# A change to a kernel

A Trainium2 kernel in raw Bass. Each change is traced through the code before it is run; then its result is given, and at the end why.

## The inputs

From the reference program:

~~~python
D_MODEL = 1024
BATCH = 1
SEQ = 256
DEPTH = 2
GRID_W = 64
CTX_LEN = 256
N_MIXERS = 2
N_RET_LAYERS = (DEPTH + 1) // 2
N_DIFF_LAYERS = DEPTH // 2
RET_HEADS = 4
RET_DK = D_MODEL // RET_HEADS
RET_DV = 2 * RET_DK
RET_CHUNK = 128
RET_IN = 2 * RET_HEADS * RET_DK + 3 * RET_HEADS * RET_DV
DIFF_HEADS = 8
DIFF_D = D_MODEL // (2 * DIFF_HEADS)
DIFF_Q_BLOCK = 128
FFN_HIDDEN = ((8 * D_MODEL // 3 + 127) // 128) * 128
CONV_W = 3
ROPE_BASE = 10000.0
EPS = 1e-6
DEPTH_2 = 1
HEAD_DIM = 64
N_HEADS_A = 8
N_HEADS_B = 8
D_A = N_HEADS_A * HEAD_DIM
D_B = N_HEADS_B * HEAD_DIM
N_IDX_HEADS = 8
IDX_DIM = 64
D_RNN = 512
N_RNN_BLOCKS = 8
RNN_BLOCK = D_RNN // N_RNN_BLOCKS
CONV_WIDTH = 4
LRU_C = 8.0
D_FF = 4 * D_MODEL
MOBA_BLOCK = 256
MOBA_TOPK = 3
DSA_MAX_TOPK = 256
Q_BLOCK = 128
N_BUCKETS = 32
MAX_DISTANCE = 128
N_BRANCHES = 3
N_ATTN_HEADS = N_HEADS_A + N_HEADS_B
NEG = -1e30
D_IN = sum(IN_SPLITS)
IN_OFFSETS = tuple(int(o) for o in np.cumsum(IN_SPLITS)[:-1])
def setup_inputs(seed=0):
    out = dict(first_inputs(seed))
    for name, value in second_inputs(seed + 1).items():
        if name != "x":
            out[name + "_2"] = value
    return out
def setup_inputs(seed=0):
    import zlib
    import numpy as np
    out = dict(_drawn_inputs(seed))
    spreads = {}
    factors = {'diff_lq1': 2.963,
     'diff_lk1': 4.29,
     'diff_lq2': 2.922,
     'diff_lk2': 3.953,
     'ffn_conv_b': 5.168,
     'b_r_2': 8.0,
     'b_i_2': 4.522}
    for name, (base, spread) in spreads.items():
        noise = np.random.default_rng([zlib.crc32(name.encode()), seed]).standard_normal(out[name].shape)
        drawn = base * np.exp(spread * noise) if base else spread * noise
        out[name] = __import__('jax').numpy.asarray(drawn.astype(out[name].dtype))
    for name, factor in factors.items():
        out[name] = (out[name] * factor).astype(out[name].dtype)
    return out
~~~

## The kernel

This version passes the check below. Parts that the changes do not touch are left out, as marked.

~~~python
import math
from contextlib import ExitStack
import numpy as np
import concourse.bass as bass
from concourse import mybir
ALU = mybir.AluOpType
ACT = mybir.ActivationFunctionType
AX = mybir.AxisListType
F32 = mybir.dt.float32
F32R = mybir.dt.float32r
BF16 = mybir.dt.bfloat16
P = 128
D = 1024
KD = D // P
SEQ, CTX = 256, 256
# ... lines 16 to 26 left out
MH = 4 * D
# ... lines 28 to 40 left out
    half = width // 2
# ... lines 42 to 141 left out
def ds(i, n):
    return slice(i, i + n) if isinstance(i, int) else bass.ds(i, n)
def build(nc, a, out):
    ctx = ExitStack()
    with ctx:
# ... lines 147 to 150 left out
        mods = nc.dram_tensor("mods", (2, 2, 6 * D), F32, kind="Internal").ap()
# ... lines 152 to 155 left out
        uh = sb("uh", [P, KD, TOK], F32R)
        ul = sb("ul", [P, KD, TOK], F32R)
        ah = sb("ah", [P, SLOTS, TOK], F32R)
        al = sb("al", [P, SLOTS, TOK], F32R)
        c32 = sb("cvec", [P, KD, 32])
        picks = sb("pick", [P, 76])
        res = sb("res", [P, 4, D])
        res0 = nc.sbuf_base - 16 * D
        junk = sb("junk", [P, D], BF16)
# ... lines 165 to 185 left out
        ps = ctx.enter_context(nc.psum_tensor("ps", [P, 8, 512], F32))
# ... lines 187 to 217 left out
        kmask = kret[:, 1024:1280].rearrange("p (a b) -> p a b", a=2)
        kcos = kret[:, 1280:1792].rearrange("p (a b) -> p a b", a=2)
        ksin = kret[:, 1792:2304].rearrange("p (a b) -> p a b", a=2)
        xn = area(8, 4, D)
        ptmp = area(0, 4, 512)
        gb = area(44, 2, D)
        gn = area(52, D)
        ytmp = area(60, 2, D)
        aring = area(71, 2, UNIT)
        rows_a, xt = [area(8 + 4 * t, D) for t in range(4)], area(24, KD, TOK)
        first = [area(kb, UNIT) for kb in (0, 4, 40, 44, 54, 58, 71, 75)]
        norm_b = (area(60, KD, SEQ), [area(kb, D) for kb in (32, 36, 0, 4)])
        gated_rows = [area(40, D), area(56, D)]
        sums = [area(24, 2, D)] * 7 + [area(36, 2, D)] * 3
        pick, rows8 = picks[:, 0:4], picks[:, 4:12]
        select = picks[:, 12:76].rearrange("p (c m) -> p c m", c=2)
        grow, gate_cols = adas[0:16, 1, P:2 * P], adas[:, 1, 0:16]
        hid = area(0, FT, TOK)
        hid2 = area(0, FT, SEQ)
        hid3 = area(0, MT, SEQ)
        lin = area(60, 2, 2, TOK)
        low_parts, low_half = area(24, 2, 4, SEQ), area(60, 2, 4, SEQ)
        ah8, al8 = (v[:, :, :].rearrange("p j (k n) -> p (j k) n", k=2) for v in (ah, al))
        dqk = area(0, 4, 512)
        drot = area(8, 2, 512)
        dqh, dkh, dql, dkl = (split_area(name, kb, n).rearrange("p (h n) -> p h n", h=2)
                              for name, kb, n in (("dqh", 12, 2 * SEQ), ("dkh", 14, 2 * TOK), ("dql", 71, 2 * SEQ), ("dkl", 73, 2 * TOK)))
        dvs = [area(18, 4, 256), area(40, 4, 256)]
        dpr = area(22, 2, 4, TOK)
        dpt = area(60, 2, 4, SEQ)
        dy = area(38, 2, 2, P)
        dcos = kdif[:, 0:128].rearrange("p (a b) -> p a b", a=2)
        dsin = kdif[:, 128:256].rearrange("p (a b) -> p a b", a=2)
        qkt5 = area(0, 5, 4, SEQ)
        zt = area(20, 2, 4, SEQ)
        kwt = area(28, SEQ)
        kit = area(29, SEQ)
        wiw = area(30, 2, 8)
        maskb = area(31, 2, SEQ)
        wk = area(33, 2, SEQ)
        causal = area(35, 2, SEQ)
        xcv = area(37, 4, SEQ)
        gy = area(41, 4, SEQ)
        rt, it = area(0, 4, SEQ), area(4, 4, SEQ)
        la, lt = area(8, 4, SEQ), area(12, 4, SEQ)
        xcp = area(63, 4, SEQ)
        wri = rows[:, 0:4, :].rearrange("p (z b) (c n) -> p z (b c) n", z=2, n=64)
        lg = area(51, 2, 6 * SEQ)
        pts = area(45, 6 * SEQ)
        rl = area(71, 8, SEQ)
        rl0 = area(51, 8, P)
        gates3 = [area(kb, 2, 2, 512) for kb in (71, 63, 20)]
        mg, mt = area(0, 4, 512), area(8, 4, 512)
        vab = res[:, 2:4, :].rearrange("p a (b c) -> p (a b) c", b=2)
        hot, tab = area(50, 384)[0:33], area(52, 16)[0:33]
        zst = rows[0:16, 0:3, :].rearrange("p a n -> p (a n)")
        fout = area(44, 2, D)
        def conv_col(n, k):
            return fcol[:, ds(k + 16, 1)] if n == TOK else fcol2[:, ds(k, 1)]
        def mcols(k, c0, n):
            return mcol[:, layer[0], k, c0:c0 + n]
        layer = [0]
        main, side = 0, 4
        def normed_out(hb, f):
            c = (f // 2 % 2) * SEQ
            return ps[:, hb + 2 * (f % 2) + f // 4, c:c + SEQ]
        def pair_of(u, q):
            return u[:, 2 * q:2 * q + 2, 0:SEQ]
        def low_pair_of(u, q):
            return u[:, 2 * q:2 * q + 2, SEQ:TOK]
        normed = ptmp.rearrange("p b (c n) -> p (b c) n", c=2)
# ... lines 289 to 295 stand in the diff
            return 0 if (h, t) == ((1, 1) if i == LAST else (1, 0)) else 2
        def score_base(i, h, t, heads_q, heads_v):
            return heads_q if (i, h, t) == (LAST, 0, 0) else heads_v + score_bank(i, h, t)
        LAST = DH // 2 - 1
        def turned_bank(i, h):
            return h if i == LAST else 0
        def shares(i, o, n=1):
            c = (72 if i == LAST else 56) + o
            return st[:, c:c + n]
        def first_unit(j):
            o = (j % 2) * UNIT
            return first_h[:, j * UNIT:(j + 1) * UNIT], first_l[j // 2][:, o:o + UNIT]
        def ahead_unit(j):
            o = (j % 2) * UNIT
            return ahead_h[:, j * UNIT:(j + 1) * UNIT], ahead_l[j // 2][:, o:o + UNIT]
        def value_bank(i, h):
            return 2 + h if i == LAST else h
        def tiles_of(nt, part):
            return range(part * nt // 2, (part + 1) * nt // 2)
        raw_loaded = [sem(f"raw_loaded{j}") for j in range(SLOTS)]
        first_loaded = [sem(f"first_loaded{j}") for j in range(8)]
        xt_act, xt_vec = sem("xt_act"), sem("xt_vec")
        rows_in = (sem("x_in"), sem("ctx_in"))
        hi_done = sem("hi_done")
        lo_done = sem("lo_done")
        ak_hi, ak_lo = sem("ak_hi"), sem("ak_lo")
        unit_used = sem("unit_used")
        turned = sem("turned")
        act_evac = sem("act_evac")
        emptied = sem("emptied")
        act_own = sem("act_own")
        vec_own = sem("vec_own")
        ident_loaded, const_loaded = sem("ident_loaded"), sem("const_loaded")
        kdif_loaded = sem("kdif_loaded")
        const_set = sem("const_set")
        rows_loaded = [sem(f"rows_loaded{n}") for n in range(5)]
        cols_ready = sem("cols_ready")
        cvec_ready, pick_loaded = sem("cvec_ready"), sem("pick_loaded")
        ada_loaded = [sem("ada_loaded0"), sem("ada_loaded1")]
        ada_used, ada_kept = sem("ada_used"), sem("ada_kept")
        ada_turned, ada_taken = sem("ada_turned"), sem("ada_taken")
        row_rms, xn_ready = sem("row_rms"), sem("xn_ready")
        part_turned, part_odd = sem("part_turned"), sem("part_odd")
        part_hi, part_low = sem("part_hi"), sem("part_low")
        part_read = sem("part_read")
        y_rms, y_gated, h_done = sem("y_rms"), sem("y_gated"), sem("h_done")
        scored, decayed = sem("scored"), sem("decayed")
        v_high, v_low, p_high, p_low = sem("v_high"), sem("v_low"), sem("p_high"), sem("p_low")
        attended, gate_rms, y_scaled, gated = sem("attended"), sem("gate_rms"), sem("y_scaled"), sem("gated")
        y_turned, yt_act, yt_vec = sem("y_turned"), sem("yt_act"), sem("yt_vec")
        ada_summed, ada_added, mods_kept = sem("ada_summed"), sem("ada_added"), sem("mods_kept")
        gate_turned, gate_kept, ada_stored = sem("gate_turned"), sem("gate_kept"), sem("ada_stored")
        residual_loaded, decay_loaded = sem("residual_loaded"), sem("decay_loaded")
        rows_done, tile_done = sem("rows_done"), sem("tile_done")
        h_ready = sem("h_ready")
        rms_done = sem("rms_done")
        rstd_ready = sem("rstd_ready")
        xn_vec = sem("xn_vec")
        acol_ready = sem("acol_ready")
        u_half = sem("u_half")
        half_done, y_squared = sem("half_done"), sem("y_squared")
        u_high = sem("u_high")
        y_gated_first = sem("y_gated_first")
        u_low = sem("u_low")
        gate_loaded = sem("gate_loaded")
        exp_arg, exp_kept, lg_ready = sem("exp_arg"), sem("exp_kept"), sem("lg_ready")
        decay_exp = sem("decay_exp")
        qk_rot = sem("qk_rot")
        ffn_lin = sem("ffn_lin")
        ffn_conv = sem("ffn_conv")
        ffn_summed, hid_ready = sem("ffn_summed"), sem("hid_ready")
# ... lines 367 to 404 left out
        def _(sp):
# ... lines 406 to 433 left out
            def load_first(n, u):
# ... lines 435 to 438 left out
                for z in range(2):
                    c = z * D + n * 256
# ... lines 441 to 470 left out
            with sp.Fori(0, 4) as i:
                S.enter(i, 2)
                load(pair(w, i * 256, i * 256 + D))
                load(cols(w, i * 256 + 2 * D, 256))
# ... lines 475 to 512 left out
            for n, (t, o) in enumerate(((0, slice(0, D)), (1, slice(0, 512)), (1, slice(512, D)))):
# ... lines 514 to 517 left out
        def _(pe):
# ... lines 519 to 536 left out
            def step_tokens(tiles, n=512, skip=lambda t: 0, fresh=False):
                hb = open_group()
                for j in units(fresh):
                    for k in range(2):
                        for t in tiles:
# ... lines 542 to 544 left out
                            mm = three(ps[:, hb + t, c:n], uh[:, f, t * P:(t + 1) * P], ul[:, f, t * P:(t + 1) * P],
                                       rh, rl, f == 0, f == KD - 1)
                    mm.then_inc(unit_used, 1)
            def step_features(fresh=False):
                hb = open_group()
                for j in units():
                    for k in range(2):
                        if fresh and (j == 0 or k == 0):
                            pe.wait_ge(u_low, j + 2 if j else k + 1)
                        for m in range(4):
                            f = 2 * j + k
                            lh, ll = (w[:, j, k * 512 + m * P:k * 512 + (m + 1) * P] for w in (wh, wl))
                            if f:
                                pe.matmul(ps[:, hb + m, 0:SEQ], ll, uh[:, f, 0:SEQ], start=False, stop=False)
                            mm = pe.matmul(ps[:, hb + m, :], lh, uh[:, f, :], start=f == 0, stop=f == KD - 1)
                            if f == 0:
                                mm = pe.matmul(ps[:, hb + m, 0:SEQ], ll, uh[:, f, 0:SEQ], start=False, stop=False)
                    mm.then_inc(unit_used, 1)
            def ada_matmuls(n, u, src, bank):
                for kk in range(2):
                    for cc in range(2):
                        q = 32 * (2 * kk + cc)
                        mm = pe.matmul(ps[q:q + 32, bank, 0:256], c32[:, 2 * u + kk, :],
                                       src[:, kk * 512 + cc * 256:kk * 512 + (cc + 1) * 256], start=u == 0, stop=u == SLOTS - 1)
                mm.then_inc(ada_used, 1)
            def turn_ada(n, bank):
                pe.wait_ge(ada_kept, n + 1)
                for x in range(2):
                    mm = pe.matmul(ps[:, bank, 4 * x:4 * x + 4], adas[:, n % 2, x * P:(x + 1) * P], pick,
                                   start=True, stop=True)
                mm.then_inc(ada_turned, 1)
            def step_down(bank0, tiles, first, last, late=True, kt=None, half=False, src=None, finish=False, apart=False):
                if late:
                    x = A.next()
                s, n = S.next(), len(tiles) // 2
                passes = [tiles[:n], tiles[n:]] if finish else [tiles]
                for p, some in enumerate(passes):
                    if p and apart:
                        finish_apart(bank0, some)
                        continue
                    for j in range(SLOTS):
                        if p == 0:
                            pe.wait_ge(lo_done, s * SLOTS + (j + 1))
                            if late:
                                pe.wait_ge(ak_lo, x * SLOTS + (j + 1))
                        for t in some:
                            if kt is None:
                                lh, ll = ah[:, j, t * P:(t + 1) * P], al[:, j, t * P:(t + 1) * P]
                            else:
                                lh, ll = (v[:, kt + j, t * P:(t + 1) * P] for v in (src or (ah8, al8)))
                            for c in ((j % 2,) if half else (0, 1)):
                                w0 = 0 if half else c * 512
                                mm = three(ps[:, bank0(t) + c, :], lh, ll, wh[:, j, w0:w0 + 512], wl[:, j, w0:w0 + 512],
                                           first and j == 0, last and j == SLOTS - 1)
                        if p == len(passes) - 1:
                            mm.then_inc(unit_used, 1)
                        elif j == SLOTS - 1:
                            mm.then_inc(rows_done, 1)
            def finish_apart(bank0, tiles):
                for c in range(2):
                    for j in range(SLOTS):
                        for t in tiles:
                            mm = three(ps[:, bank0(t) + c, :], ah[:, j, t * P:(t + 1) * P], al[:, j, t * P:(t + 1) * P],
                                       wh[:, j, c * 512:c * 512 + 512], wl[:, j, c * 512:c * 512 + 512], False, j == SLOTS - 1)
                        if c:
                            mm.then_inc(unit_used, 1)
                        elif j == SLOTS - 1:
                            mm.then_inc(half_done, 1)
            def turn_rows(batch, n, loads):
                pe.wait_ge(rows_loaded[batch], 16 * loads)
                begin_row()
                pe.transpose(ps[:, side, 0:n], rows[0:n, batch, :], ident[0:n, 0:n]).then_inc(turned, 1)
            row_groups = Count()
            def begin_row():
                G.next()
                if row_groups.next():
                    pe.wait_ge(emptied, row_groups.now() - 1)
            turned_norms = [0]
            def turn_normed(ahead):
                half = open_group()
                turned_norms[0] += 1
                def turn(t, f):
                    return pe.transpose(norm_turned(half, f)[:, t * P:(t + 1) * P], xn[:, t, f * P:(f + 1) * P], ident[:, :])
# ... lines 628 to 641 stand in the diff
            def all_emptied():
                pe.wait_ge(emptied, G.now())
            pe.wait_ge(ident_loaded, 16)
            def turn_part(tile0, xns, hb, tiles=range(2)):
                for t in tiles:
                    pe.wait_ge(xn_ready, tile0 + t + 1)
                    for f in range(KD):
                        mm = pe.transpose(normed_out(hb, f)[:, t * P:(t + 1) * P], xns[t][:, f * P:(f + 1) * P], ident[:, :])
                if tiles[-1] == 1:
                    mm.then_inc(part_turned, 1)
            turn_rows(0, 16, 2)
            pe.wait_ge(cvec_ready, 1)
            pe.wait_ge(pick_loaded, 16)
            def first_ada(n, u):
                if u == 0 and n > 1:
                    pe.wait_ge(ada_kept, n - 1)
                i = 4 * n + u
                pe.wait_ge(first_loaded[i % 8], 32 * (i // 8 + 1))
                ada_matmuls(n, u, first[i % 8], side + 3 - n % 2)
            def first_turn(n):
                if n:
                    pe.wait_ge(ada_taken, n)
                turn_ada(n, side + 1)
            def turn_table():
                pe.wait_ge(hot_loaded, 32)
                pe.wait_ge(const_set, 3)
                begin_row()
                pe.matmul(ps[0:16, side, 0:384], tab, hot, start=True, stop=True).then_inc(turned, 1)
            def qk_product(half, j, k, m, c, n):
                f, o = 2 * j + k, k * 512 + m * P
                return three(ps[:, half + m, c:c + n], wh[:, j, o:o + P], wl[:, j, o:o + P], uh[:, f, c:c + n], ul[:, f, c:c + n],
                             f == 0 and c == 0, f == KD - 1)
            def dense_first(half):
                G.next()
                S.next()
                for j in range(SLOTS):
                    pe.wait_ge(lo_done, j + 1)
                    for z in range(2):
                        pe.wait_ge(part_low, 2 * j + z + 1 if j == 0 else 2 * j + 2)
                        for i in range(4):
                            if (j, z, i) == (0, 0, 2):
                                pe.wait_ge(xt_vec, 2)
                            if j == 0:
                                for m in (i // 2 * 2, i // 2 * 2 + 1):
                                    mm = qk_product(half, j, i % 2, m, z * SEQ, SEQ)
                            else:
                                mm = qk_product(half, j, z, i, 0, TOK)
                            if z and i == 3:
                                mm.then_inc(unit_used, 1)
                            yield j, z, i
            keep_clock(ps[:, side + 3, 384:TOK], 8)
            for u in range(2):
                first_ada(0, u)
            turn_part(0, rows_a[0:2], main)
            turn_rows(2, 96, 2)
            keep_clock(ps[:, side + 2, 384:TOK], 4)
            for u in range(2, SLOTS):
                first_ada(0, u)
            turn_rows(1, 113, 9)
            first_turn(0)
            pe.wait_ge(xt_act, 1)
            pe.wait_ge(xt_vec, 1)
            turn_part(2, rows_a[2:4], main)
            keep_clock(ps[:, side + 2, 384:TOK], 4)
            pe.wait_ge(xt_act, 2)
            for j, z, i in dense_first(main):
                if (z, i) == (0, 0) and j < 3:
                    for u in range(SLOTS):
                        first_ada(j + 1, u)
                elif (z, i) == (0, 1) and j < 3:
                    first_turn(j + 1)
# ... lines 713 to 716 left out
            def dense_tokens(half):
                G.next()
                base = S.next() * SLOTS
                for j in range(SLOTS):
                    pe.wait_ge(lo_done, base + j + 1)
                    for k in range(2):
                        f = 2 * j + k
                        for t in range(4):
                            mm = three(ps[:, half + t, :], uh[:, f, t * P:(t + 1) * P], ul[:, f, t * P:(t + 1) * P],
                                       wh[:, j, k * 512:(k + 1) * 512], wl[:, j, k * 512:(k + 1) * 512], f == 0, f == KD - 1)
# ... lines 727 to 881 left out
            def dense_features(half, passes=((0, TOK),), fresh=0):
# ... lines 883 to 886 left out
                for x, (c, n) in enumerate(passes):
                    for j in range(SLOTS):
# ... lines 889 to 891 left out
                        for k in range(2):
                            f = 2 * j + k
                            for m in range(4):
                                o = k * 512 + m * P
                                mm = three(ps[:, half + m, c:c + n], wh[:, j, o:o + P], wl[:, j, o:o + P], uh[:, f, c:c + n],
                                           ul[:, f, c:c + n], f == 0, f == KD - 1)
# ... lines 898 to 995 left out
            def score(i, h, t):
# ... lines 997 to 1010 left out
                for n, (q, k) in enumerate(((dqh, dkh), (dql, dkh), (dqh, dkl))):
                    for c in range(2):
                        r = slice(64 * c, 64 * c + 64)
# ... lines 1014 to 1040 left out
            def project_qk(i):
# ... lines 1042 to 1052 left out
                for x, tiles in enumerate(passes):
                    for j in range(SLOTS):
# ... lines 1055 to 1058 left out
                        for k in range(2):
                            f = 2 * j + k
                            for t in tiles:
                                c = 0 if t < 2 else 256
                                mm = three(ps[:, heads_q + t, c:512], uh[:, f, t * P:(t + 1) * P], ul[:, f, t * P:(t + 1) * P],
                                           unit_h[:, k * 512 + c:(k + 1) * 512], unit_l[:, k * 512 + c:(k + 1) * 512],
                                           f == 0, f == KD - 1)
# ... lines 1066 to 1068 left out
            def project_v(i):
# ... lines 1070 to 1074 left out
                for j in units():
                    for k in range(2):
                        f = 2 * j + k
                        for t in range(4):
                            mm = three(ps[:, heads_v + t, 0:256],
                                       uh[:, f, t * P:(t + 1) * P], ul[:, f, t * P:(t + 1) * P],
                                       wh[:, j, k * 256:(k + 1) * 256], wl[:, j, k * 256:(k + 1) * 256],
                                       f == 0, f == KD - 1)
# ... lines 1083 to 1097 left out
            def heads_apart(units):
                for c in range(2):
                    for j in units:
                        k = SLOTS + j
                        mm = three(ps[:, heads_q + 2 + c, :], ah8[:, k, P:2 * P], al8[:, k, P:2 * P],
                                   wh[:, j, c * 512:(c + 1) * 512], wl[:, j, c * 512:(c + 1) * 512], k == 0, k == KD - 1)
# ... lines 1104 to 1107 left out
            def project_heads():
# ... lines 1109 to 1111 left out
                for s in range(2):
                    base = S.next() * SLOTS
                    for half in (range(0, 2), range(2, 4)):
                        apart = s == 1 and half[0] == 2
                        for z in ((0,), (1,)) if apart else ((0, 1),):
# ... lines 1117 to 1119 left out
                            for j in half:
# ... lines 1121 to 1123 left out
                                for t in z:
                                    for c in range(2):
                                        mm = three(ps[:, heads_q + 2 * t + c, :], ah8[:, k, t * P:(t + 1) * P], al8[:, k, t * P:(t + 1) * P],
                                                   wh[:, j, c * 512:(c + 1) * 512], wl[:, j, c * 512:(c + 1) * 512], k == 0, k == KD - 1)
# ... lines 1128 to 1180 left out
            def turn_tile(t):
                n = 3 * turned_norms[0] - 2
                for f in range(KD):
                    if f % 4 == 0:
                        pe.wait_ge(xn_vec, n + 2 * t + f // 4)
                    mm = pe.transpose(ps[:, tiles_half + 2 * t + f // 4, (f % 4) * P:(f % 4 + 1) * P], xn[:, t, f * P:(f + 1) * P], ident[:, :])
                    if f % 4 == 3:
                        mm.then_inc(turned, 1)
            def mix_first():
# ... lines 1190 to 1193 left out
                for units_of, t in ((range(0, 3), 0), (range(0, 3), 1), (range(3, 4), 0), (range(3, 4), 1)):
                    for j in units_of:
# ... lines 1196 to 1200 left out
                        for k in range(2):
                            f = 2 * j + k
                            mm = three(ps[:, half + t, :], uh[:, f, t * P:(t + 1) * P], ul[:, f, t * P:(t + 1) * P],
                                       unit_h[:, k * 512:(k + 1) * 512], unit_l[:, k * 512:(k + 1) * 512], f == 0, f == KD - 1)
# ... lines 1205 to 1212 left out
            def mix_step(kind, fresh=False):
# ... lines 1214 to 1216 left out
                for j in units(fresh):
                    for k in range(2):
                        f = 2 * j + k
                        if kind == "f":
                            for m in range(4):
                                o = k * 512 + m * P
                                mm = three(ps[:, half + m, 0:SEQ], wh[:, j, o:o + P], wl[:, j, o:o + P],
                                           uh[:, f, 0:SEQ], ul[:, f, 0:SEQ], f == 0, f == KD - 1)
                        elif kind == "kw":
                            mm = three(ps[0:72, half, 0:SEQ], wh[:, j, k * 72:(k + 1) * 72], wl[:, j, k * 72:(k + 1) * 72],
                                       uh[:, f, 0:SEQ], ul[:, f, 0:SEQ], f == 0, f == KD - 1)
                        else:
                            for t in range(2):
                                mm = three(ps[:, half + t, :], uh[:, f, t * P:(t + 1) * P], ul[:, f, t * P:(t + 1) * P],
                                           wh[:, j, k * 512:(k + 1) * 512], wl[:, j, k * 512:(k + 1) * 512], f == 0, f == KD - 1)
# ... lines 1232 to 1235 left out
            def head_rows(h):
                return slice(64 * (h % 2), 64 * (h % 2) + 64), h // 2
# ... lines 1238 to 1248 left out
            def recurrent_gates(half):
                pe.wait_ge(mix_loaded, 64)
                pe.wait_ge(xcv_ready, 1)
                for z in range(2):
                    for b in range(8):
                        r, m = slice(64 * (b % 2), 64 * (b % 2) + 64), b // 2
# ... lines 1255 to 1386 left out
            def tile_apart(half, lh8, ll8, kt):
                for c in range(2):
                    for j in range(SLOTS):
# ... lines 1390 to 1395 left out
                        if (c, j) == (1, 0):
                            raw_half[0] = open_group()
                            turn_raw(0, range(KD))
# ... lines 1399 to 1401 left out
            def turn_raw(t, features):
                pe.wait_ge(h_ready, 7 + (t + features[0] // 4 if t else 0))
                for f in features:
                    mm = pe.transpose(raw_turned(raw_half[0], f)[:, t * P:(t + 1) * P], res[:, t, f * P:(f + 1) * P], ident[:, :])
                    if t:
                        mm.then_inc(turned, 1)
            def step_raw(low):
                hb = 4 * (G.next() % 2)
                s = S.next()
                for j in range(SLOTS):
                    pe.wait_ge(lo_done, s * SLOTS + (j + 1))
                    unit_h, unit_l = first_unit(j) if j < 3 else (wh[:, j, :], wl[:, j, :])
                    for k in range(2):
                        f = 2 * j + k
                        pe.wait_ge(u_low, low + f + 1)
                        for m in range(4):
                            if (f, m) == (0, 3):
                                pe.wait_ge(h_ready, 9)
                            o = slice(k * 512 + m * P, k * 512 + (m + 1) * P)
                            if f:
                                pe.matmul(ps[:, hb + m, 0:SEQ], unit_l[:, o], uh[:, f, 0:SEQ], start=False, stop=False)
                            mm = pe.matmul(ps[:, hb + m, :], unit_h[:, o], uh[:, f, :], start=f == 0, stop=f == KD - 1)
# ... lines 1424 to 1426 left out
                    if j == 0:
                        pe.wait_ge(u_low, low + 4)
                        turn_raw(1, range(4, KD))
            def turn_merged(t, half):
                pe.wait_ge(merged, t + 1)
                for f in range(KD):
# ... lines 1433 to 1468 left out
        def _(act):
# ... lines 1470 to 1491 left out
            def group_full():
# ... lines 1493 to 1495 left out
                act.wait_ge(turned, Q.next() + 1)
# ... lines 1497 to 1505 left out
            def row_square(src, t, square, root, done):
                T.settle()
                T.mark(act.activation(junk[:, :], src, ACT.Square, scale=float(D) ** -0.5,
# ... lines 1509 to 1548 left out
            def square_half(src, c, done, o=1, spread=True):
                T.settle()
                T.mark(act.activation(junk[:, 0:512], src, ACT.Square, scale=float(D) ** -0.5,
# ... lines 1552 to 1558 left out
            def norm_first():
# ... lines 1560 to 1562 left out
                T.mark(rms((0,), lambda t: res[:, t, :], D, (0, 4)), rms_done)
# ... lines 1564 to 1574 left out
            def prep():
# ... lines 1576 to 1580 left out
                T.mark(feature(uh[:, 0, 0:SEQ], 0), u_high)
                act.wait_ge(u_half, 1)
                T.mark(feature(uh[:, 1, 0:SEQ], 1), u_high)
                act.wait_ge(u_half, 2)
                for q in range(1, SLOTS):
                    act.wait_ge(turned, Q.next() + 1)
                    T.mark(feature(normed[:, 2 * q, :], 2 * q), act_own)
                    T.settle()
                    act.wait_ge(u_half, q + 2)
                    T.mark(act.activation(pair_of(uh, q), pair_of(normed, q), ACT.Copy), u_high)
# ... lines 1591 to 1612 left out
            def keep_xt(z):
                act.wait_ge(part_turned, z + 1)
                T.mark(act.activation(xt[:, 0:KD:2, z * SEQ:(z + 1) * SEQ],
# ... lines 1616 to 1805 left out
            def finish_rows():
# ... lines 1807 to 1822 left out
                T.mark(rms((1,), lambda t: res[:, t, :], D, (0, 4)), rms_done)
# ... lines 1824 to 1883 left out
            for f in range(0, KD, 2):
                T.mark(act.activation(norm_b[0][:, f, :], normed_out(side, f), ACT.Identity, scale=acol[:, 0, f:f + 1], bias=shift(0, f)),
                       part_read if f == KD - 2 else act_own)
# ... lines 1887 to 1933 left out
            def root_values(heads=range(2)):
                T.settle()
                c = slice(2 * heads[0], 2 * heads[-1] + 2)
# ... lines 1937 to 2020 left out
            def tile_highs(t):
                cols = slice(t * P, (t + 1) * P)
                for b in range(2):
                    act.wait_ge(turned, Q.next() + 1)
                    T.mark(act.activation(uh[:, 4 * b:4 * b + 4, cols], ps[:, tiles_half + 2 * t + b, :].rearrange("p (f n) -> p f n", f=4), ACT.Copy), u_high)
# ... lines 2026 to 2029 left out
            T.mark(act.activation(junk[:, :], ps[:, hb:hb + 2, :], ACT.Square, scale=float(D) ** -0.5,
# ... lines 2031 to 2202 left out
            def raw_highs(features):
                for f in features:
                    act.wait_ge(turned, Q.next() + 1)
                    T.mark(act.activation(uh[:, f, 0:SEQ], raw_turned(raw_half, f), ACT.Copy, scale=acol[:, 0, f:f + 1]), u_high)
            raw_highs(range(4))
            raw_highs(range(4, KD))
            split(units=range(3, 4))
            for t in range(2):
# ... lines 2211 to 2213 left out
                T.mark(act.activation(junk[:, :], res[:, t, :], ACT.Square, scale=float(D) ** -0.5, accum_out=st[:, 30 + t:31 + t]), rms_done)
# ... lines 2215 to 2245 left out
            T.mark(rms((0,), lambda t: res[:, t, :], D, (0, 4)), rms_done)
            wait_residual(1)
            for c in range(2):
                if c:
                    wait_residual(2)
                T.mark(act.activation(junk[:, 0:512], res[:, 1, c * 512:c * 512 + 512], ACT.Square, scale=float(D) ** -0.5,
# ... lines 2252 to 2257 left out
        def _(vec):
# ... lines 2259 to 2276 left out
            def group_full():
# ... lines 2278 to 2280 left out
                vec.wait_ge(turned, Q.next() + 1)
# ... lines 2282 to 2303 left out
            def sum_unit(u):
                q, k = divmod(u, KD)
# ... lines 2306 to 2366 left out
            def norm_rows(t, parts):
                rms_parts[0] += 1
                vec.wait_ge(rms_done, rms_parts[0])
                T.mark(vec.reciprocal(st[:, 8 + t:9 + t], st[:, 4 + t:5 + t]), rstd_ready)
                T.settle()
                for o in parts:
                    T.mark(vec.tensor_scalar(xn[:, t, o], res[:, t, o], st[:, 8 + t:9 + t], None, ALU.mult), xn_vec)
            rms_parts, highs = [0], [0]
            whole, parted = (slice(0, D),), (slice(0, 512), slice(512, D))
# ... lines 2376 to 2382 left out
            def prep(scale0):
                def feature(f):
                    T.mark(vec.tensor_scalar(normed[:, f, :], norm_turned(hb, f), acol[:, 0, f:f + 1],
                                             mcols(0, scale0 - 8 + f, 1), ALU.mult, ALU.add), u_half)
                def low(src, dst):
                    highs[0] += 1
                    vec.wait_ge(u_high, highs[0])
# ... lines 2390 to 2397 left out
                vec.wait_ge(u_high, highs[0] + 1)
                feature(0)
                low_one(0)
                vec.wait_ge(u_high, highs[0] + 1)
                vec.wait_ge(turned, Q.next() + 1)
                feature(3)
                low_one(1)
                vec.wait_ge(turned, Q.next() + 1)
                feature(5)
                low_pair(1)
                vec.wait_ge(turned, Q.next() + 1)
# ... lines 2409 to 2433 left out
            def keep_xt(z):
                vec.wait_ge(part_turned, z + 1)
                T.mark(vec.tensor_copy(xt[:, 1:KD:2, z * SEQ:(z + 1) * SEQ],
                                       ps[:, main + 2:main + 4, :].rearrange("p b (c n) -> p (b c) n", c=2)), xt_vec)
            def first_scales(f0, f1):
                T.settle()
                for k in range(2):
                    c = slice(f0, f1)
# ... lines 2442 to 2444 left out
            def apply_first(j, parts=(0, 1)):
# ... lines 2446 to 2454 left out
                for k in parts:
                    vec.wait_ge(part_hi, 2 * j + k + 1)
                    o = slice(k * SEQ, (k + 1) * SEQ)
# ... lines 2458 to 2495 left out
            def rotate(h):
# ... lines 2497 to 2502 left out
                for to in (0, 64):
                    i, u = slice(64 - to, 128 - to), slice(to, to + 64)
# ... lines 2505 to 2609 left out
                gate(4 * h, main)
                sum_slot(d + 3, 2)
                ahead(range(1, 2))
                take_mods(2 * h, main)
                sum_slot(d + 3, 3)
                gate(4 * h + 1, main)
                ahead(range(2, 3))
            step_full()
            close()
            split_rows(0, 0, range(3, 4))
            split_rows(0, 1, range(0, 1))
            gate(4 * RH - 2, side)
            split_rows(0, 1, range(1, 3))
            gate(4 * RH - 1, side)
            split_rows(0, 1, range(3, 4))
            split_rows(0, 2, range(0, 2))
            take_y(2 * RH - 2, side)
            split_rows(0, 2, range(2, 3))
            take_y(2 * RH - 1, side)
            split_rows(0, 2, range(3, 4))
            T.settle()
            vec.wait_ge(yt_act, 2 * RH)
            split_rows(0, 3, range(4))
            F = Count()
            gates = [0, 0]
            def project(source, n, nt, gate_dmas):
                T.settle()
                split(512, lambda j: source(4 + j // 2), n)
                with vec.Fori(0, 3) as i:
                    W.enter(i, 1)
                    A.enter(i, 1)
                    T.enter(i, {lo_done: 4, ak_lo: 4})
                    split(UNIT, lambda j: source(i * 4 + (6 + j)), n)
                W.leave(3)
                A.leave(3)
                T.leave(3)
                take_gates(nt, gate_dmas)
                split(UNIT, lambda j: source(18 + j), n)
                S.base += 6
            def take_gates(nt, dmas):
                if gates[0] == 0:
                    vec.wait_ge(residual_loaded, 32)
                gates[0] += 16 * dmas
                vec.wait_ge(gate_loaded, gates[0])
                for k in range(nt // 2):
                    T.mark(vec.tensor_tensor(gb[:, k, :], gb[:, k, :], gn, ALU.mult), vec_own)
            squared = [0]
            def gate_y(b, t, o, done, first=False):
                if not first:
                    squared[0] += 1
                    vec.wait_ge(y_squared, squared[0])
                n = (o.stop - o.start) // 512
                T.settle()
                T.mark(vec.tensor_tensor(ytmp[:, t, o].rearrange("p (c n) -> p c n", c=n), ps[:, b:b + n, :],
                                         gb[:, 0, o].rearrange("p (c n) -> p c n", c=n), ALU.mult), done)
            def add_gated(t, parts):
                act_read()
                T.settle()
                own(vec.reciprocal(st[:, 8 + t:9 + t], st[:, 4 + t:5 + t]))
                for o in parts:
                    T.mark(vec.scalar_tensor_tensor(out=res[:, t, o], in0=ytmp[:, t, o], scalar=st[:, 8 + t:9 + t],
                                                    in1=res[:, t, o], op0=ALU.mult, op1=ALU.add), h_ready)
            def finish_rows(gain0, scale0):
                row_scales(gain0, scale0)
                half = 4 * (par.next() % 2)
                vec.wait_ge(rows_done, 2)
                gate_y(half + 1, 0, parted[1], y_gated_first, first=True)
                gate_y(half, 0, parted[0], vec_own)
                vec.wait_ge(half_done, 1)
                gate_y(half + 2, 1, parted[0], y_gated_first, first=True)
                add_gated(0, whole)
# ... lines 2681 to 2687 stand in the diff
                seqs = n // SEQ
                if n == SEQ:
                    act_read()
                    T.mark(vec.tensor_tensor(lin[:, p, :, SEQ:TOK], ps[:, hb + 2:hb + 4, 0:SEQ], low_parts[:, p, 2:4, :], ALU.add), ffn_summed)
                    T.mark(vec.tensor_tensor(hid2[:, ds(ft, 2), :], ps[:, hb:hb + 2, 0:SEQ], low_parts[:, p, 0:2, :], ALU.add), emptied)
                vec.wait_ge(ffn_lin, F.next() + 1)
                views = [(lin[:, p, m, 0:n].rearrange("p (s n) -> p s n", s=seqs),
                          (ps[:, hb + 2 + m, 0:n] if n == TOK else lin[:, p, m, SEQ:TOK]).rearrange("p (s n) -> p s n", s=seqs)) for m in range(2)]
                for tap in (0, 2):
                    for m, (x, g) in enumerate(views):
                        o, i_ = (x[:, :, 1:SEQ], g[:, :, 0:SEQ - 1]) if tap == 0 else (x[:, :, 0:SEQ - 1], g[:, :, 1:SEQ])
                        T.mark(vec.scalar_tensor_tensor(out=o, in0=i_, scalar=conv_col(n, ft + (tap * FT + m)),
                                                        in1=o, op0=ALU.mult, op1=ALU.add),
                               ffn_conv if (tap, m) == (2, 1) else vec_own)
                    if tap == 0:
                        T.settle()
                act_read()
                if n == TOK:
                    T.mark(vec.tensor_tensor(hid[:, ds(ft, 2), :], lin[:, p, :, :], ps[:, hb:hb + 2, :], ALU.mult), emptied)
                else:
                    o = hid2[:, ds(ft, 2), :]
                    T.mark(vec.tensor_tensor(o, o, lin[:, p, :, 0:SEQ], ALU.mult), hid_ready)
            def split_ahead(units):
                s = W.next() if units[-1] == SLOTS - 1 else W.now()
                for j in units:
                    vec.wait_ge(hi_done, s * SLOTS + (j + 1))
                    h, l = ahead_unit(j)
                    T.mark(vec.tensor_tensor(l, raw[:, j, :], h, ALU.subtract), lo_done)
            def gate_row(n, half):
                vec.wait_ge(y_rms, n + 1)
                t = n % 4
                own(vec.reciprocal(st[:, 48 + t:49 + t], st[:, 44 + t:45 + t]))
                b, x = half + 2 * (t % 2), gated_rows[t % 2]
                T.mark(vec.scalar_tensor_tensor(out=x.rearrange("p (c n) -> p c n", c=2), in0=ps[:, b:b + 2, :],
                                                scalar=st[:, 48 + t:49 + t],
                                                in1=gb[:, t // 2, :].rearrange("p (c n) -> p c n", c=2),
                                                op0=ALU.mult, op1=ALU.mult), y_gated)
                T.settle()
                T.mark(vec.tensor_tensor(res[:, t, :], res[:, t, :], x, ALU.add), h_done)
            def gate_rows(n, half):
                for t in (1, 0):
                    if t == 0:
                        vec.wait_ge(y_rms, n + 1)
                    b = half + 2 * t
                    T.mark(vec.tensor_tensor(gated_rows[t].rearrange("p (c n) -> p c n", c=2), ps[:, b:b + 2, :],
                                             gb[:, n % 4 // 2, :].rearrange("p (c n) -> p c n", c=2), ALU.mult), y_gated)
                T.settle()
                for t in range(2):
                    vec.wait_ge(y_rms, n + 1 + t)
                    r = (n + t) % 4
                    own(vec.reciprocal(st[:, 48 + r:49 + r], st[:, 44 + r:45 + r]))
                    T.mark(vec.scalar_tensor_tensor(out=res[:, r, :], in0=gated_rows[t], scalar=st[:, 48 + r:49 + r],
                                                    in1=res[:, r, :], op0=ALU.mult, op1=ALU.add), h_done)
            split_rows(1, 0, range(0, 3))
            take_gates(4, 3)
            split_rows(1, 0, range(3, 4))
            gate_row(0, main)
            gate_row(1, main)
            tick(emptied)
            split_rows(1, 1, range(0, 1))
            normalise_row(4, 0, norm_b[1][0])
            split_rows(1, 1, range(1, 2))
            normalise_row(5, 1, norm_b[1][1])
            split_rows(1, 1, range(2, 4))
            split_rows(1, 2, range(4))
            scales(16, 32)
            split_rows(1, 3, range(0, 1))
            apply_part(2, main, norm_b[0], 0, 24, lambda j: split_rows(1, 3, range(j + 1, j + 2)) if j < SLOTS - 1 else None)
            split()
            S.base += 2 * RH
# ... lines 2758 to 2869 left out
            def scale_values(i, heads=range(2)):
                vec.wait_ge(drms_done, i + heads[-1] + 1 if i == LAST else i + 1)
                T.settle()
                c = slice(2 * heads[0], 2 * heads[-1] + 2)
# ... lines 2874 to 2957 left out
            def gained_rows(t):
# ... lines 2959 to 2962 left out
                for o in parted:
                    T.mark(vec.scalar_tensor_tensor(out=xn[:, t, o], in0=res[:, t, o], scalar=st[:, 8 + t:9 + t], in1=gn[:, o],
                                                    op0=ALU.mult, op1=ALU.mult), xn_vec)
            def tile_low(t, b):
                cols = slice(t * P, (t + 1) * P)
                highs[0] += 1
                vec.wait_ge(u_high, highs[0])
# ... lines 2970 to 2975 left out
            gate_y(half + 2, 1, parted[0], vec_own)
# ... lines 2977 to 2979 left out
            gate_y(half + 3, 1, parted[1], emptied)
# ... lines 2981 to 2983 left out
            add_gated(1, parted)
# ... lines 2985 to 3203 left out
            def gate_tile(t, half):
                o = slice(2 * t, 2 * t + 2)
                T.mark(vec.scalar_tensor_tensor(out=mt[:, o, :], in0=gates3[2][:, t, :, :], scalar=1.0, in1=ps[:, half + 2 * t:half + 2 * t + 2, :],
                                                op0=ALU.add, op1=ALU.mult), emptied if t else vec_own)
            def merge_tile(t):
                T.settle()
                o = slice(2 * t, 2 * t + 2)
                T.mark(vec.tensor_tensor(mg[:, o, :], mg[:, o, :], mt[:, o, :], ALU.add), merged)
            def take_merged(t, half):
                vec.wait_ge(mg_hi, t + 1)
                cols = slice(SEQ + t * P, SEQ + (t + 1) * P)
# ... lines 3215 to 3238 left out
            def add_plain(t, c, n):
                T.settle()
                o = slice(c * 512, (c + n) * 512)
# ... lines 3242 to 3255 left out
            def raw_lows(features):
                for f in features:
                    highs[0] += 1
                    vec.wait_ge(u_high, highs[0])
# ... lines 3260 to 3266 left out
            raw_lows(range(4, KD))
# ... lines 3268 to 3309 left out
            def add_scaled(t, c, n):
                T.settle()
                o = slice(c * 512, (c + n) * 512)
# ... lines 3313 to 3326 left out
            by_gain(1, parted[0])
            vec.wait_ge(unit_used, S.now() * SLOTS)
            add_scaled(1, 1, 1)
            by_gain(1, parted[1])
            by_root(1, parted)
        @block.gpsimd
        def _(pool):
# ... lines 3334 to 3359 left out
            def load_gates(l, conds, part, gain):
                for c in range(conds):
                    pool.dma_start(gb[:, c, :], mods[l, c, part * D:(part + 1) * D].unsqueeze(0).to_broadcast([P, D])).then_inc(gate_loaded, 16)
                pool.dma_start(gn, a["norm_g"][l, gain].unsqueeze(0).to_broadcast([P, D])).then_inc(gate_loaded, 16)
            def load_mods(u):
                q, k = divmod(u, KD)
# ... lines 3366 to 3368 left out
                pool.dma_start(aring[:, u % 2, :], a["ada_w"][l].rearrange("(k p) n -> k p n", p=P)[k][:, n * D:(n + 1) * D]).then_inc(ada_loaded[u % 2], 16)
            def store_gate(q):
                l, n = MODS[q]
                pool.wait_ge(gate_kept, GATES.index(q) + 1)
                pool.dma_start(bass.AP(mods.tensor, mods.offset + l * 12 * D + n * D, [[6 * D, 2], [P, 8], [1, P]]),
# ... lines 3374 to 3406 left out
            pool.dma_start(gn, a["norm_mix_g_2"].to_broadcast([P, D])).then_inc(gain_loaded, 16)
# ... lines 3408 to 3421 left out
            pool.dma_start(gn, a["final_norm_g_2"].unsqueeze(0).to_broadcast([P, D])).then_inc(gain_loaded, 16)
def kernel(**inputs):
# ... lines 3424 to 3431 left out
    out = nc.dram_tensor("out_x", (1, SEQ, D), F32, kind="ExternalOutput").ap()
# ... lines 3433 to 3435 left out
~~~

## The check

Each version is built for the chip and then run in the instruction-level simulator with its race detector on. The run must end, and the outputs must be finite and agree with the reference within bounds. A version can fail by a data race, a semaphore race, a deadlock, NaN or inf, wrong values, a read of memory that it has not written, or a refusal by the build. The simulator fills memory that was never written with NaN and refuses most reads of bytes that still belong to an earlier tile. The race detector takes semaphore waits and drains, with what follows from them, as order. Queue order serves between TensorE's matmuls and transposes, except in the row-tile case below; on another engine it does not order a compute instruction's write after an earlier compute instruction's read, whatever the distance. It also counts as data races, when nothing orders them, two engines on one PSUM bank and 32-partition quadrant, reads included; two matmuls from different row tiles of one tiling mode into one bank and quadrant; and two Pool instructions in which different Q7 cores both read or both write the same 16 partitions, the cores being counted from each operand's start partition. A wait on an engine's compute instruction covers its earlier compute instructions. Most reads of SBUF or PSUM bytes last written under another tensor's name are refused, padding included.

## Change 1, to the kernel above

~~~diff
--- before.py
+++ after.py
@@ -289,7 +289,8 @@
         def turned_tile(half, f, c0, c1):
             return ps[:, half + f % 4, c0:c1]
         def norm_turned(half, f):
-            return ps[:, half + 2 * (f // 4) + f % 2, (f % 4 // 2) * SEQ:(f % 4 // 2 + 1) * SEQ]
+            b, o = ((0, 0), (2, 0), (2, SEQ), (0, SEQ))[f // 2]
+            return ps[:, half + b + f % 2, o:o + SEQ]
         def raw_turned(half, f):
             return ps[:, half + f % 4, (f // 4) * SEQ:(f // 4 + 1) * SEQ]
         def score_bank(i, h, t):
@@ -628,14 +629,20 @@
                 n = 3 * turned_norms[0] - 2
                 keep_clock(ps[:, half + 3, 384:TOK], ahead)
                 pe.wait_ge(xn_vec, n)
-                for f in range(KD):
+                for f in range(KD - 2):
                     turn(0, f)
-                for f in range(KD):
-                    if f % 4 == 0:
-                        pe.wait_ge(xn_vec, n + 1 + f // 4)
+                for f in range(KD - 2):
+                    if f in (0, 2):
+                        pe.wait_ge(xn_vec, n + 1 + f // 2)
                     mm = turn(1, f)
-                    if f % 4 == 3:
-                        mm.then_inc(turned, 2)
+                    if f % 2:
+                        mm.then_inc(turned, 1)
+                pe.wait_ge(u_half, 2)
+                pe.wait_ge(u_high, 2)
+                for f in range(KD - 2, KD):
+                    turn(0, f)
+                    mm = turn(1, f)
+                mm.then_inc(turned, 1)
             def keep_clock(o, n):
                 for _ in range(n):
                     pe.matmul(o, ident[:, :], ident[:, :], start=True, stop=True)
@@ -2681,7 +2688,7 @@
                 gate_y(half + 3, 1, parted[1], emptied)
                 add_gated(1, parted)
                 norm_rows(0, whole)
-                norm_rows(1, parted)
+                norm_rows(1, (slice(0, 256), slice(256, D)))
             def read_ffn(ft, n):
                 p = par.base % 2
                 hb = step_full()
~~~

### Trace

1. The diff, hunk by hunk.
 - `norm_turned`: maps feature f to a bank and 256-column half by the table `((0, 0), (2, 0), (2, SEQ), (0, SEQ))[f // 2]`. It touches the four PSUM banks half..half+3.
 - `turn_normed` (PE): the first loops shrink to f = 0..5. The xn_vec waits move to f = 0 and f = 2, and `turned` rises by 1 after f = 1, 3, 5. Features 6 and 7 are turned behind waits on `u_half` and `u_high`, then `turned` rises by 1.
 - `finish_rows` (Vector): `norm_rows(1, ...)` is split at column 256 instead of 512.

2. Bank map, by hand.
 - Before: f0 b0 low half, f1 b1 low, f2 b0 high, f3 b1 high, f4 b2 low, f5 b3 low, f6 b2 high, f7 b3 high.
 - After: f0 b0 low, f1 b1 low, f2 b2 low, f3 b3 low, f4 b2 high, f5 b3 high, f6 b0 high, f7 b1 high.
 - Each f has its own 256 columns, at most 512 per bank, so nothing overlaps or leaves a bank. Writer and readers call the same function, and `normed[:, f, :]` is still indexed by f. The layout alone gives right values.

3. xn_vec counts. `norm_rows(0, whole)` marks one and `norm_rows(1, ...)` marks two, three in all, which matches `n = 3 * turned_norms[0] - 2`. For the first call n = 1: PE waits 1 for row tile 0, then 2 at f = 0 and 3 at f = 2 of tile 1. The first part now writes columns 0..255, which are features 0 and 1; the second writes 256..1023, features 2 to 7. Every transpose of tile 1 has its columns written. This closes on `pe.wait_ge(xn_vec, n + 1 + f // 2)`.

4. `turned` counts. Before, the total was 2 + 2 = 4; now it is 1 at each of f = 1, 3, 5 and at the end, again 4. On the consumer side, the Activation loop `for q in range(1, SLOTS)` makes three waits, so one remains for the group's start. Vector has one before `feature(3)`, one before `feature(5)`, one after `low_pair(1)`, and a first one by its group start. The lines of the start are left out, but a total of four fits the old producer exactly. With base T, q = 1 waits T+2, q = 2 waits T+3 and q = 3 waits T+4.
 Data readiness: T+1 covers features 0 and 1, T+2 covers 2 and 3, T+3 covers 4 and 5, T+4 covers 6 and 7. Tile 0 of features 0 to 5 was turned earlier on the same PE queue. No read precedes its data.

5. Can the new waits on PE close a cycle? PE waits `u_half` 2 and `u_high` 2 after raising `turned` to T+3. Activation's feature 0 gives u_high 1; it then waits u_half 1, reads feature 1 and gives u_high 2. Vector waits for u_high 1 and runs `feature(0)`; the u_half mark before that, which Activation needs, lies in left-out lines, and by symmetry is feature 1. These need only T+1, already given. Activation's absolute `u_half` waits 1, 2 and q + 2 agree with PE's absolute 2. No deadlock shows.

6. Are features 6 and 7 safe in banks 0 and 1? Their writes enter the upper halves of the banks in which features 0 and 1 are read. u_high 2 covers Activation's reads of features 0 and 1. u_half 2 covers Vector's two reads, ending with `feature(0)`. After that no reader uses banks 0 and 1 until T+4. Activation then reads f6 in bank 0 and Vector f7 in bank 1. This closes on the two added waits.

7. Do Activation and Vector meet in one bank? q = 1: Activation reads f2 in bank 2, Vector f3 in bank 3. q = 2: f4 in bank 2, f5 in bank 3. For q = 3: bank 0 against bank 1. If one engine runs ahead it stays in its own bank of the pair. The even/odd division holds.

8. What does PE do in banks 2 and 3 while features 2 and 3 are read? The order on PE in the tile-1 loop is:
 - f = 2: wait xn_vec 3, transpose into bank 2 low;
 - f = 3: transpose into bank 3 low, `turned` becomes T+2;
 - f = 4: transpose into bank 2 high, with no wait before it;
 - f = 5: transpose into bank 3 high, `turned` becomes T+3;
 - only then `pe.wait_ge(u_half, 2)`.
 The Activation side is `act.wait_ge(turned, Q.next() + 1)` with value T+2, then `feature(normed[:, 2 * q, :], 2 * q)` with q = 1, a read of bank 2 low. T+2 is met by the completion of the f = 3 transpose, so it covers nothing of f = 4. The Vector side waits T+2 and runs `feature(3)`, a read of bank 3 low, against PE's f = 5 write of bank 3 high.

9. Does another wait order these? Activation also waited u_half 2, which Vector posts after reading features 1 and 0; these depend on `turned` T+1 and on u_high 1. Vector waited u_high 2, posted by Activation's feature 1, again resting on T+1. No part of that chain contains the f = 4 or f = 5 transposes. In the other direction, PE waits on no reader before f = 4. Both orders are therefore open.
 The different column halves do not help: the Trainium skill's PSUM page says collisions go by bank and 32-partition quadrant, not by address, with disjoint columns colliding too. Both accesses span all 128 partitions.

10. Was this separation present before? T+2 was met at the f = 3 transpose, while features 2 and 3 lay in banks 0 and 1 and PE went on into banks 2 and 3. The new table puts features 4 and 5 beside 2 and 3, and the protection added covers only banks 0 and 1. Could the finer counts reflect a later wait for q = 1? Reaching T+3 at q = 1 would need five waits against four increments, and q = 3 would wait T+5. The printed waits exclude that.
 In practice the PE may well finish f = 4 and f = 5 before Activation's third read, since two reader round trips come first. That is timing, not order; a detector that goes by semaphore waits finds none.

11. Weighing. Counts, data readiness, deadlock and layout close, and values would be right if the timing held. The fault is the unordered pair of PE's `turn(1, 4)` in bank half+2 with Activation's read of feature 2, and likewise `turn(1, 5)` in bank half+3 with Vector's `feature(3)`. The forecast is a data race by PSUM bank conflict in the first normed group turned this way. The remaining doubt is in the left-out start of `prep`.

Verdict before the run: it fails with a data race (chance of passing: 12 in 100).

### Result

The version failed with a data race.

~~~text
PsumBankConflict: PSUM bank conflict (core 0): Activation READ(ps) and the earlier PE WRITE(ps) both use PSUM bank 2, partitions 0-31, and nothing orders them: the earlier instruction is PE instruction #5499 and engine Activation is only synchronized with PE instructions through #5498.
Prior Instruction I-6953 :  PE Matmult out=[dt.float32@ps_set+1408:[[4096, 128], [1, 128]]] in=[dt.float32@ident_set:[[128, 128], [1, 128]], dt.float32@arena_set+3584:[[20224, 128], [1, 128]]] start_tensor_calc=True stop_tensor_calc=True is_transpose=True tile_size=(128, 128) tile_position=(0, 0) 
Current Instruction I-11127 : ACT Activation wait:S[turned]>=8 out=[dt.float32@arena_set+512:[[20224, 128], [1, 256]]] in=[dt.float32@ps_set+1024:[[4096, 128], [1, 256]], dt.float32@mcol_set+122:[[192, 128], [1, 1]], dt.float32@acol_set+2:[[16, 128], [1, 1]], 0] func=ActivationFunctionType.Identity  update:S[act_own]++1
~~~

## Trying a fix

Steps 8 and 9 found this. PE's write at `ps_set+1408` (#5499) is `turn(1, 4)`, bank 2 high half. Activation's read at `ps_set+1024` is feature 2, admitted by `turned` 8, the f = 3 transpose (#5498). T+2 must cover all writes to banks 2 and 3.

~~~diff
--- before.py
+++ after.py
@@ -636,6 +636,6 @@
                         pe.wait_ge(xn_vec, n + 1 + f // 2)
                     mm = turn(1, f)
-                    if f % 2:
-                        mm.then_inc(turned, 1)
+                    if f in (1, 5):
+                        mm.then_inc(turned, 1 + f // 4)
                 pe.wait_ge(u_half, 2)
                 pe.wait_ge(u_high, 2)
~~~

`turned` now rises by 1 at f = 1, by 2 at f = 5 and by 1 at the end, still four. T+2 and T+3 then follow every write to banks half+2 and half+3, for Activation and Vector alike. PE's `u_half` and `u_high` waits need only T+1, so no cycle appears. The banks of features 6 and 7 stay guarded. The remaining risk is a left-out reader or a second caller with other counts; it seems small. Chance of passing: 88 in 100.

The patched version passed the check.

The pass confirms the patched counts in the simulator; the patched version was not run on a chip. It cures the fault for both readers but holds features 2 and 3 back until f = 5, giving up their overlap with f = 4 and f = 5. "T+2 must cover all writes" is one way: PE could instead wait for the readers before f = 4. "need only T+1" rests on left-out Vector lines.

## Why change 1 failed

The deciding rule is conflict by bank and 32-partition quadrant, whatever the columns; it comes from the check and its message. The Trainium skill's "PSUM — Partial Sum Buffer" page gives it for silicon: an actual overlap raises `PSUM_COLLISION` and can corrupt the read. The chip is exposed too, though whether this timing overlaps was not run. Before the change, features 2 and 3 lay in banks 0 and 1 while PE went on into banks 2 and 3.

The trace in hindsight. Step 8 decided it, with step 9 excluding any other order. The message confirms the bank, the engine pair and the T+2 value, with T = 6. Step 5 guessed Vector's first mark "by symmetry is feature 1" from left-out lines, and step 9 relied on it for `u_half` 2; the reported synchronization through only #5498 settles that no such chain covers f = 4. Step 4 inferred the group-start wait, which 8 as T+2 supports. The second pair named, PE's feature 5 write against Vector's `feature(3)`, is not in the message and is likely; the patched version lacks it, since the increment now follows f = 5.

To carry over. When a change of PSUM layout or of an increment leaves a later write in a bank and 32-partition quadrant that an earlier increment already releases to a reader on another engine, check that the increment follows that write too, not just the writes to the columns read, or that the later write waits for the reader.
